# A change to a kernel

A Trainium2 kernel in raw Bass. Each change is traced through the code before it is run; then its result is given, and at the end why.

## The inputs

From the reference program:

~~~python
D_MODEL = 1024
BATCH = 1
SEQ = 256
DEPTH = 1
GRID_W = 64
CTX_LEN = 256
HEAD_DIM = 64
A_HEADS = 8
A_KV_HEADS = 2
A_GROUP = A_HEADS // A_KV_HEADS
A_WIDTH = A_HEADS * HEAD_DIM
B_HEADS = 4
B_V_DIM = 2 * HEAD_DIM
B_WIDTH = B_HEADS * B_V_DIM
N_BRANCH = 2
A_Q_COLS = A_HEADS * HEAD_DIM
A_KV_COLS = A_KV_HEADS * HEAD_DIM
B_QK_COLS = B_HEADS * 2 * HEAD_DIM
IN_SPLIT = [A_Q_COLS, A_KV_COLS, A_KV_COLS, B_QK_COLS, B_QK_COLS, B_WIDTH, D_MODEL, D_MODEL]
IN_COLS = sum(IN_SPLIT)
IN_OFFSETS = [int(v) for v in np.cumsum(IN_SPLIT)[:-1]]
ROPE_THETA = 10000.0
AXIS_PAIRS = HEAD_DIM // 4
Q_BLOCK = 128
N_EXPERTS = 32
TOP_K = 4
D_EXPERT = D_MODEL
SWIGLU_LIMIT = 7.0
SWIGLU_ALPHA = 1.702
MOE_BLOCK = 128
N_MOD = 6
EPS = 1e-6
SUBLN_EPS = 1e-5
DEPTH_2 = 2
N_MIXERS = 4
F32 = jnp.float32
OUT_SCALE = 0.5
A_HEADS_2 = 4
A_DQK = 128
A_DV = 256
A_CHUNK = 64
A_IN = 2 * A_HEADS_2 * A_DQK + 2 * A_HEADS_2 * A_DV + 2 * A_HEADS_2
B_HEADS_2 = 8
B_DH = 128
B_BLOCK = 256
def setup_inputs(seed=0):
    out = dict(first_inputs(seed))
    for name, value in second_inputs(seed + 1).items():
        if name != "x":
            out[name + "_2"] = value
    return out
def setup_inputs(seed=0):
    import zlib
    import numpy as np
    out = dict(_drawn_inputs(seed))
    spreads = {}
    factors = {'norm_attn': 4.703,
     'q_norm_a': 8.0,
     'k_norm_a': 8.0,
     'q_norm_b': 7.121,
     'k_norm_b': 7.069,
     'lambda_q1': 4.512,
     'lambda_q2': 8.0,
     'lambda_k2': 4.711,
     'subln_b': 4.081,
     'router_b': 4.101,
     'b_gate': 8.0,
     'b_up': 8.0,
     'b_down': 8.0,
     'norm_mix_2': 4.642,
     'norm_ffn_2': 5.021,
     'a_g_out_2': 8.0,
     'b_g_q_2': 8.0,
     'b_g_k_2': 8.0}
    for name, (base, spread) in spreads.items():
        noise = np.random.default_rng([zlib.crc32(name.encode()), seed]).standard_normal(out[name].shape)
        drawn = base * np.exp(spread * noise) if base else spread * noise
        out[name] = jnp.asarray(drawn.astype(out[name].dtype))
    for name, factor in factors.items():
        out[name] = (out[name] * factor).astype(out[name].dtype)
    return out
~~~

## The kernel

This version passes the check below. Parts that the changes do not touch are left out, as marked.

~~~python
from contextlib import ExitStack
import math
import numpy as np
import concourse.bass as bass
import concourse.mybir as mybir
F32 = mybir.dt.float32
F32R = mybir.dt.float32r
I32 = mybir.dt.int32
ALU = mybir.AluOpType
ACT = mybir.ActivationFunctionType
AX = mybir.AxisListType.X
T = 256
D = 1024
KT = 8
NE = 32
EPS = 1e-6
NEG = -1e30
LAM_INIT = 0.8 - 0.6 * math.exp(0.0)
DFF = 2816
FK = DFF // 128
SLOT = 4096
NSLOT = 6
CAP = 64
LIMIT = CAP
ARENA = 20800
PCOL = {}
_at = 0
for _name, _n in (("norm_attn", 8), ("qna", 1), ("kna", 1), ("qnb", 1), ("knb", 1), ("subln", 1),
                  ("norm_mlp", 8), ("c2", 16), ("b_ada", 96), ("b_gate", 256), ("b_up", 256),
                  ("norm_mix", 16), ("norm_ffn", 16), ("a_g_out", 8), ("gq", 1), ("gk", 1),
                  ("lam", 4), ("bi", 1), ("bf", 1)):
    PCOL[_name] = _at
    _at += _n
NP = _at
CCOL = {}
_at = 0
for _name, _n in (("ident", 128), ("ones", 128), ("e1", 63), ("e2", 62), ("r1", 128), ("r2", 128), ("swp", 128),
                  ("cos1", 256), ("sin1", 256), ("mask0", 256), ("mask1", 256), ("inv", 1), ("iota", 128), ("sel2", 2)):
    CCOL[_name] = _at
    _at += _n
NCC = _at
def shape_constants():
    c = np.zeros((128, NCC), np.float32)
    def put(name, a):
        c[:, CCOL[name]:CCOL[name] + a.shape[1]] = a
    i = np.arange(128)
    put("ident", np.eye(128, dtype=np.float32))
    put("ones", np.ones((128, 128), np.float32))
    put("e1", np.tile(np.arange(63) == 31, (128, 1)).astype(np.float32))
    put("e2", (np.arange(62)[None, :] == 30 + i[:, None] // 64).astype(np.float32))
    r = np.zeros((128, 128), np.float32)
    r[i[1::2], i[0::2]] = -1.0
    r[i[0::2], i[1::2]] = 1.0
    put("r1", r)
    r = np.zeros((128, 128), np.float32)
    r[i[16:32], i[0:16]] = -1.0
    r[i[0:16], i[16:32]] = 1.0
    put("r2", r)
    put("swp", ((i[:, None] + 64) % 128 == i[None, :]).astype(np.float32))
    n = np.arange(T)
    inv = (1.0 / (np.float32(10000.0) ** (np.arange(16, dtype=np.float32) / np.float32(16)))).astype(np.float32)
    ang = np.concatenate([(n // 64).astype(np.float32)[:, None] * inv,
                          (n % 64).astype(np.float32)[:, None] * inv], axis=1)
    pair = (i % 64) // 2
    put("cos1", np.cos(ang.astype(np.float64)).astype(np.float32).T[pair])
    put("sin1", np.sin(ang.astype(np.float64)).astype(np.float32).T[pair])
    for q in range(2):
        put(f"mask{q}", np.where(n[None, :] <= i[:, None] + 128 * q, 0.0, NEG).astype(np.float32))
    iv = np.zeros(128, np.float32)
    half = (np.float32(500000.0) ** (-np.arange(16, dtype=np.float32) * np.float32(2.0 / 32))).astype(np.float32)
    iv[0:16] = half
    iv[16:32] = half
    put("inv", iv[:, None])
    put("sel2", (i[:, None] % 32 == np.arange(2)[None, :]).astype(np.float32))
    put("iota", np.tile(np.arange(128, dtype=np.float32) % CAP, (128, 1)))
    return c
class Queue:
    def __init__(self, sem):
        self.sem, self.n, self.items, self.met = sem, 0, [], {}
    def _waits(self, needs):
        top = {}
        def walk(x):
            if x is None:
                return
            if isinstance(x, list):
                for y in x:
                    walk(y)
                return
            k = id(x[0])
            if x[1] > self.met.get(k, 0) and x[1] > top.get(k, (None, 0))[1]:
                top[k] = x
        for x in needs:
            walk(x)
        for k, x in top.items():
            self.met[k] = x[1]
        return list(top.values())
    def __call__(self, fn, *needs):
        self.n += 1
        self.items.append((self._waits(needs), fn, self.sem, 1))
        return (self.sem, self.n)
    def dma(self, fn, sem, count, *needs):
        self.items.append((self._waits(needs), fn, sem, 16))
        return (sem, count)
    def last(self):
        return (self.sem, self.n)
    def wait(self, *needs):
        self.items.append((self._waits(needs), None, None, 0))
    def replay(self, eng):
        self.play(eng, self.items)
    def play(self, eng, items):
        for waits, fn, sem, inc in items:
            for s, v in waits:
                eng.wait_ge(s, v)
            if sem == "fork":
                flag, within, beyond = fn
                count = eng.value_load(flag, min_val=0, max_val=T)
                with eng.If(count <= inc):
                    self.play(eng, within)
                with eng.Else():
                    self.play(eng, beyond)
            elif sem == "pad":
                eng.sem_inc(self.sem, inc)
            elif fn is not None:
                fn(eng).then_inc(sem, inc)
class Ring:
    def __init__(self, aps):
        self.aps, self.free = aps, [(k, []) for k in range(len(aps))]
    def take(self):
        assert self.free, "no buffer of the ring is free"
        k, readers = self.free.pop(0)
        return k, self.aps[k], readers
    def give(self, k, *readers):
        self.free.append((k, list(readers)))
def pipeline(gens, width):
    gens, active = list(gens), []
    while gens or active:
        if gens and len(active) < width:
            active.append(gens.pop(0))
        still = []
        for g in active:
            try:
                next(g)
                still.append(g)
            except StopIteration:
                pass
        active = still
def build(nc, A, stage=99):
    with ExitStack() as ctx:
        def sb(name, shape, dt=F32):
            return ctx.enter_context(nc.sbuf_tensor(name, shape, dt))
        def sem(name):
            return ctx.enter_context(nc.semaphore(name))
        pe, dve, act, pool, sp = (Queue(sem(f"s_{n}")) for n in ("pe", "dve", "act", "pool", "sp"))
        con = sb("con", [128, NCC])
        par = sb("par", [128, NP])
        xT = sb("xT", [128, KT, T])
        bdn = sb("bdn", [NE, D])
        rw = sb("rw", [128, KT, NE])
        rb = sb("rb", [128, NE])
        wgt = sb("wgt", [128, KT, 8])
        pos = sb("pos", [128, T], I32)
        small = sb("small", [128, 640])
        ringt = sb("ring", [128, NSLOT, SLOT])
        mod = sb("mod", [128, 96])
        rsn = sb("rsn", [128, T])
        smcol = sb("smcol", [128, 256])
        PS = [ctx.enter_context(nc.psum_tensor(f"ps{i}", [128, 512], F32)) for i in range(8)]
        s_ld = sem("s_ld")
        s_ldp = sem("s_ldp")
        s_ldx = sem("s_ldx")
        s_slot = [sem(f"s_slot{i}") for i in range(NSLOT)]
        s_out = sem("s_out")
        s_brow = sem("s_brow")
        def C(name, w=128, p=128):
            return con[0:p, CCOL[name]:CCOL[name] + w]
        def P(name, j=0, w=1, p=128):
            return par[0:p, PCOL[name] + j:PCOL[name] + j + w]
        def load(dst, src, sem=None):
            sem = sem or s_ld
            nld[id(sem)] = nld.get(id(sem), 0) + 16
            return act.dma(lambda e: e.dma_start(dst, src), sem, nld[id(sem)])
        nld = {}
        at = [0]
        rest = ctx.enter_context(ExitStack())
        nph = [0]
        def lay(*parts):
            rest.close()
            nph[0] += 1
            left = ARENA - sum(int(np.prod(p[1:])) for p in parts)
            out = [rest.enter_context(nc.sbuf_tensor(f"part{nph[0]}_{i}", list(p), F32R)) for i, p in enumerate(parts)]
            at[:] = [0, rest.enter_context(nc.sbuf_tensor(f"arena{nph[0]}", [128, left], F32)), left]
            return out
        lay()
        def alloc(cols, p=128):
            a = at[1][0:p, at[0]:at[0] + cols]
            at[0] += cols
            assert at[0] <= at[2], at[0]
            return a
        def alloc3(k, n, p=128):
            return alloc(k * n, p).rearrange("p (k n) -> p k n", k=k)
        smat = [0]
        def tiny(cols, p=128):
            a = small[0:p, smat[0]:smat[0] + cols]
            smat[0] += cols
            assert smat[0] <= 640, smat[0]
            return a
        def phase(*parts):
            ends = [pe.last(), dve.last(), act.last(), pool.last()]
            for q in (pe, dve, act, pool):
                q.wait(ends)
            smat[0] = 0
            return lay(*parts)
        ctxT = alloc3(KT, T)
        load(par[:, :], A["par"], s_ldp)
        ldp = load(con[:, :], A["con"], s_ldp)
        load(xT[:, :, :], A["xT"].rearrange("(k p) n -> p k n", p=128), s_ldx)
        ldx = load(ctxT[:, :, :], A["ctxT"].rearrange("(k p) n -> p k n", p=128), s_ldx)
        load(bdn[:, :], A["b_down"][0])
        load(rw[:, :, :], A["router_w"][0].rearrange("(k p) n -> p k n", p=128))
        load(rb[:, :], A["router_b"].partition_broadcast(128) if False else A["router_b"].broadcast_to([128, NE]))
        load(wgt[:, :, :], A["a_w_in"][0].rearrange("(k p) n -> p k n", p=128)[:, :, 3072:3080])
        ldr = load(pos[:, :], A["positions"].broadcast_to([128, T]))
        slot_n = [0] * NSLOT
        slots = Ring([ringt[:, i, :] for i in range(NSLOT)])
        class Slot:
            def __init__(self, key, src, k, n, ends=None):
                self.key = key
                self.k, ap, free = slots.take()
                self.ap = ap[:, 0:k * n].rearrange("p (k n) -> p k n", k=k)
                for dst, src in ([(self.ap, src)] if ends is None else ends(self.ap)):
                    slot_n[self.k] += 16
                    self.tok = sp.dma(lambda e, dst=dst, src=src: e.dma_start(dst, src), s_slot[self.k],
                                      slot_n[self.k], free)
            def done(self, *toks):
                slots.give(self.k, *toks)
        early = []
        def wcols(w, c0, n=512, k0=0, k=8, ahead=False):
            key = (w.tensor.name, w.offset, c0, n, k0, k)
            if early and not ahead:
                assert early[0].key == key, (early[0].key, key)
                return early.pop(0)
            slot = Slot(key, w.rearrange("(k p) n -> p k n", p=128)[:, k0:k0 + k, c0:c0 + n], k, n)
            if ahead:
                early.append(slot)
            return slot
        queues = [pe, dve, act, pool, sp]
        def fork(flag, t_flag, limit, within, beyond, extra):
            base = [(q.n, dict(q.met)) for q in queues]
            state = (list(bank.free), list(slots.free), list(slot_n), list(early), list(extra.free))
            ends, bodies, left = [], [], []
            kept = [q.items for q in queues]
            for body in (within, beyond):
                bank.free, slots.free, slot_n[:], early[:], extra.free = (list(x) for x in state)
                for q, (n, met) in zip(queues, base):
                    q.n, q.met, q.items = n, dict(met), []
                body()
                ends.append([q.n for q in queues])
                bodies.append([q.items for q in queues])
                left.append(([k for k, _ in slots.free], list(slot_n), [(x.k, x.key) for x in early]))
            assert left[0] == left[1]
            for i, q in enumerate(queues):
                q.n = max(e[i] for e in ends)
                for e, items in zip(ends, bodies):
                    if e[i] < q.n:
                        items[i].append(([(q.sem, e[i])], None, "pad", q.n - e[i]))
                q.items, q.met = kept[i], dict(base[i][1])
                if bodies[0][i] or bodies[1][i]:
                    q.wait(t_flag)
                    q.items.append(([], (flag, bodies[0][i], bodies[1][i]), "fork", limit))
            end = [q.last() for q in (pe, dve, act)]
            bank.free = [(k, end) for k in range(8)]
            slots.free = [(k, end) for k, _ in slots.free]
            return end
        bank = Ring([p[:, :] for p in PS])
        def mms(out, pairs, *needs, each=None):
            pairs = list(pairs)
            if each is not None and pe.met.get(id(each[-1][0]), 0) < each[-1][1]:
                for i, ((l, r), t) in enumerate(zip(pairs, each)):
                    m = pe(lambda e, i=i, l=l, r=r: e.matmul(out, l, r, start=i == 0, stop=i == len(pairs) - 1,
                                                             skip_group_check=True), t, *needs)
                return m
            def go(e):
                for i, (l, r) in enumerate(pairs):
                    m = e.matmul(out, l, r, start=i == 0, stop=i == len(pairs) - 1, skip_group_check=True)
                return m
            return pe(go, *needs)
        def tt(q, out, a, b, op, *needs):
            return q(lambda e: e.tensor_tensor(out, a, b, op), *needs)
        def ts(q, out, a, s1, s2, op0, op1, *needs):
            if op1 is None:
                return q(lambda e: e.tensor_scalar(out, a, s1, None, op0), *needs)
            return q(lambda e: e.tensor_scalar(out, a, s1, s2, op0, op1), *needs)
        def stt(out, a, s, b, op0, op1, *needs, acc=None):
            if acc is None:
                return dve(lambda e: e.scalar_tensor_tensor(out, a, s, b, op0, op1), *needs)
            return dve(lambda e: e.scalar_tensor_tensor(out, a, s, b, op0, op1, accum_out=acc), *needs)
        def af(out, a, func, *needs, **kw):
            return act(lambda e: e.activation(out, a, func, **kw), *needs)
        def inv_rms(out, ss_ps, ss_tok, n, eps, free):
            a = ts(dve, out, ss_ps, 1.0 / n, eps, ALU.mult, ALU.add, ss_tok, free)
            b = af(out, out, ACT.Sqrt, a)
            c = dve(lambda e: e.reciprocal(out, out), b)
            return c, a
        def norm_full(src, src_tok, rs, sqb, free):
            s = af(sqb[:, :, :], src, ACT.Square, src_tok, free)
            b, ps, fr = bank.take()
            m = mms(ps[:, 0:T], [(C("ones"), sqb[:, k, :]) for k in range(KT)], s, ldp, fr)
            t, used = inv_rms(rs, ps[:, 0:T], m, D, EPS, free)
            bank.give(b, used)
            return t
        class SumSquares:
            def __init__(self, ring):
                self.ring, self.n, self.pend = ring, 0, None
                self.b, self.ps, self.fr = bank.take()
            def chunk(self, c, t):
                k, s, f = self.ring.take()
                t = af(s[:, 0:T], xT[:, c, :], ACT.Square, t, f)
                self.flush()
                self.pend = (k, s, t)
            def flush(self):
                if self.pend is not None:
                    k, s, t = self.pend
                    first, last, out = self.n == 0, self.n == KT - 1, self.ps[:, 0:T]
                    self.m = pe(lambda e: e.matmul(out, C("ones"), s[:, 0:T], start=first, stop=last,
                                                   skip_group_check=True), t, self.fr)
                    self.ring.give(k, self.m)
                    self.n, self.pend = self.n + 1, None
            def finish(self):
                self.flush()
                assert self.n == KT
                t, used = inv_rms(rsn[:, :], self.ps[:, 0:T], self.m, D, EPS, None)
                bank.give(self.b, used)
                return t
# ... lines 334 to 340 left out
        T_ = {}
        scr = Ring([alloc(512) for _ in range(6)])
# ... lines 343 to 345 left out
            def go(e):
                for r in range(2):
                    for g in range(4):
                        m = e.matmul(ps[32 * g:32 * g + 32, :], c32[:, g + 4 * r, :], w.ap[:, g + 4 * r, :],
                                     start=r == 0, stop=r == 1, skip_group_check=True)
                return m
# ... lines 352 to 359 left out
            def go2(e):
                for j in range(4):
                    m = e.matmul(ps2[:, 2 * j:2 * j + 2], rows[:, 128 * j:128 * j + 128], C("sel2", 2),
                                 start=True, stop=True, skip_group_check=True)
                return m
# ... lines 365 to 375 left out
        def M(part, k, who=0):
            j = 2 * (8 * part + k) + who
            return mod[:, j:j + 1]
# ... lines 379 to 384 left out
        def modulated(src, dst, rs, t_rs, gcol, shcol, t_g, scr):
            out = []
            for k in range(KT):
                n, buf, fr = scr.take()
                a = stt(buf[:, 0:T], src[:, k, :], gcol(k), rs, ALU.mult, ALU.mult, t_rs, t_g, fr)
                b = af(dst[:, k, :], buf[:, 0:T], ACT.Identity, a, bias=shcol(k))
                scr.give(n, b)
                out.append(b)
            return out
# ... lines 394 to 406 left out
            def __init__(self, n, per, div, eps):
                self.left, self.n, self.per, self.div, self.eps = n, n, per, div, eps
                self.b, self.ps, self.fr = bank.take()
            def add(self, row, sq, *needs):
                e1 = C("e1", 63)[:, 31 - row:63 - row] if self.per == 1 else C("e2", 62)[:, 30 - row:62 - row]
                first, self.left = self.left == self.n, self.left - 1
                last = self.left == 0
                ps = self.ps
                self.m = pe(lambda e: e.matmul(ps[0:32, 0:T], e1, sq, start=first, stop=last, skip_group_check=True),
                            self.fr, ldp, *needs)
                return self.m
            def finish(self, scale=None):
                assert self.left == 0
                self.k, rs, fs = scr.take()
                self.rs = rs[0:32, 0:T]
                r = self.rs
                t = ts(dve, r, self.ps[0:32, 0:T], 1.0 / self.div, self.eps, ALU.mult, ALU.add, self.m, fs)
                bank.give(self.b, t)
                t = af(r, r, ACT.Sqrt, t)
                t = dve(lambda e: e.reciprocal(r, r), t)
                if scale is not None:
                    t = ts(dve, r, r, scale, None, ALU.mult, None, t)
                self.tok = t
            def spread(self, row, out, *needs):
                rs, w = self.rs, 128 // self.per
                def go(e):
                    for r in range(self.per):
                        m = e.matmul(out[w * r:w * r + w, :], C("ident")[0:32, row + r:row + r + 1].to_broadcast([32, w]),
                                     rs, start=True, stop=True, skip_group_check=True)
                    return m
                return pe(go, self.tok, *needs)
            def close(self, *toks):
                scr.give(self.k, *toks)
# ... lines 440 to 476 left out
        def mixed(*lists):
            out = []
            for j in range(max(len(x) for x in lists)):
                out += [x[j] for x in lists if j < len(x)]
            return out
# ... lines 482 to 492 left out
        def value_chunk(w, c0, n, j, dst, key, done=False):
            h, tk, q = four[j]
            b, ps, fr = bank.take()
            m = mms(ps[:, 0:n], [(h[:, k, 128 * q:128 * q + 128], w.ap[:, k, c0:c0 + n]) for k in range(KT)],
                    w.tok, tk, fr)
            if done:
                w.done(m)
            yield
            T_[key, j] = af(dst, ps[:, 0:n], ACT.Copy, m)
            bank.give(b, T_[key, j])
            yield
# ... lines 504 to 541 left out
        PT = Ring([alloc3(4, T), sq[:, 0:4, :], sq[:, 4:8, :]])
        smn = [0]
        def smc():
            smn[0] = (smn[0] + 1) % 64
            return smcol[:, 4 * smn[0]:4 * smn[0] + 4]
# ... lines 547 to 565 left out
        def turn(p, tp, n, pt, qt, ftok):
            b, ps, fr = bank.take()
            def go(e):
                for j in range(n // 128):
                    mm = e.transpose(ps[:, 128 * j:128 * j + 128], p[:, 128 * j:128 * j + 128], C("ident"))
                return mm
            m = pe(go, tp, fr, ldp)
            src = ps[:, 0:n].rearrange("p (j q) -> p j q", q=128)
            t = af(pt[:, 0:n // 128, 128 * qt:128 * qt + 128], src, ACT.Copy, m, ftok)
            bank.give(b, t)
            return m, t
        def last_of(gen):
            r = None
            for r in gen:
                if r is None:
                    yield
            return r
# ... lines 583 to 659 left out
        NB = Norms(4, 1, 128, 1e-5)
# ... lines 661 to 706 left out
        def moe(t_x, following):
# ... lines 708 to 720 left out
            for q in range(2):
                b, ps, fr = bank.take()
                m = mms(ps[:, 0:NE], [(h2[:, k, 128 * q:128 * q + 128], rw[:, k, :]) for k in range(KT)], t_h, fr)
                L, E_, G, Q, R_ = (tiny(NE) for _ in range(5))
# ... lines 725 to 751 left out
            most = alloc(NE, 1)
            flag = alloc(4, 1).bitcast(I32)[:, 0:1]
            posK = tiny(64).rearrange("p (q e) -> p q e", q=2)
            t_cnt = dve(lambda e: e.tensor_tensor_scan(cnt, mT, mT, 0.0, ALU.add, ALU.bypass), tm)
# ... lines 756 to 764 left out
            bank.give(b, t, t_pos)
            t_flag = dve(lambda e: e.tensor_copy(flag, most[:, 0:1]), t)
            Wg, Wu, Wd = A["w_gate"][0], A["w_up"][0], A["w_down"][0]
            order = [(Wg, 0), (Wu, 0), (Wg, 4), (Wu, 4), (Wd, 0), (Wd, 4)]
# ... lines 769 to 772 left out
            act.dma(lambda e: e.dma_start(brow[0:NE, 0, :], A["b_gate"][0]), s_brow, 16, t_z)
            t_br = act.dma(lambda e: e.dma_start(brow[0:NE, 1, :], A["b_up"][0]), s_brow, 32)
            assert len(bank.free) == 8
            before = [r for _, r in bank.free]
            Y = [PS[4 + c // 2][:, T * (c % 2):T * (c % 2) + T] for c in range(8)]
# ... lines 778 to 786 left out
                    def go(e, ps=ps, q=q, g=g):
                        for j in range(4):
                            m = e.transpose(ps[:, 128 * j:128 * j + 128],
                                            h2[:, 4 * g + j, 128 * q:128 * q + 128], C("ident"))
                        return m
                    m = pe(go, t_h, fr)
                    t_tok = af(htok[:, q, 512 * g:512 * g + 512], ps, ACT.Copy, m)
                    bank.give(b, t_tok)
            mark = at[0]
            def finish(m):
                ss = SumSquares(scr)
                for c in range(8):
                    ss.chunk(c, stt(xT[:, c, :], Y[c], M(5, c), xT[:, c, :], ALU.mult, ALU.add, m))
                ss.finish()
                for args in following:
                    wcols(*args, ahead=True)
            def swiglu(out, ps, gsl, usl, ex, f, m, s, fs, scale_by, free):
                n = gsl.stop - gsl.start
                g, u = s[:, 0:n], s[:, T:T + n]
                t1 = ts(dve, g, ps[:, gsl], P("b_gate", 8 * ex + f), 7.0, ALU.add, ALU.min, m, fs)
                t2 = ts(dve, u, ps[:, usl], P("b_up", 8 * ex + f), 7.0, ALU.add, ALU.min, m, fs)
                t3 = af(out, g, ACT.Sigmoid, t1, free, scale=1.702)
                t4 = ts(dve, u, u, -7.0, 1.0, ALU.max, ALU.add, t2)
                if scale_by is not None:
                    t4 = tt(dve, u, u, scale_by[0], ALU.mult, t4, scale_by[1])
                t5 = tt(dve, g, g, u, ALU.mult, t4, t3)
                return tt(dve, out, out, g, ALU.mult, t5), t2
            def routed():
                at[0] = mark
                xgs = Ring([alloc3(KT, CAP) for _ in range(2)])
                aTs = Ring([alloc3(KT, CAP) for _ in range(2)])
                ygs = Ring([alloc(512) for _ in range(2)])
                PwTs = Ring([alloc(T) for _ in range(2)])
                Ss = Ring([alloc(6 * CAP) for _ in range(2)])
                guss = Ring([alloc3(3, D, CAP) for _ in range(2)])
                def select(ex):
                    kS_, S, fS = Ss.take()
                    for q in range(2):
                        t1 = ts(dve, S[:, CAP * q:CAP * q + CAP], C("iota", CAP), posK[:, q, ex:ex + 1], None,
                                ALU.is_equal, None, t_pos, fS)
                    for q in range(2):
                        t2 = ts(dve, S[:, 2 * CAP * (q + 1):2 * CAP * (q + 2)], C("iota"), posK[:, q, ex:ex + 1],
                                Gs[q][0][:, ex:ex + 1], ALU.is_equal, ALU.mult, t_pos, fS)
                    return kS_, S, t1, t2
                def gather(kS_, S, t1, t2):
                    kx, xg, fx = xgs.take()
                    kp, PwT, fp = PwTs.take()
                    b, ps, fr = bank.take()
                    def go(e):
                        for j in range(KT):
                            for q in range(2):
                                m = e.matmul(ps[:, CAP * j:CAP * j + CAP], htok[:, q, 128 * j:128 * j + 128],
                                             S[:, CAP * q:CAP * q + CAP], start=q == 0, stop=q == 1,
                                             skip_group_check=True)
                        return m
                    m = pe(go, t1, t_tok, fr)
                    t = af(xg[:, :, :], ps.rearrange("p (j s) -> p j s", j=KT), ACT.Copy, m, fx)
                    bank.give(b, t)
                    b2, ps2, fr2 = bank.take()
                    def go2(e):
                        for q in range(2):
                            m = e.transpose(ps2[:, 128 * q:128 * q + 128], S[:, 2 * CAP * (q + 1):2 * CAP * (q + 2)],
                                            C("ident"))
                        return m
                    m = pe(go2, t2, fr2)
                    tp = af(PwT, ps2[:, 0:T], ACT.Copy, m, fp)
                    bank.give(b2, tp)
                    Ss.give(kS_, m)
                    return kx, xg, t, kp, PwT, tp
                def gate_up(ex, xg, t_xg):
                    two = [bank.take() for _ in range(2)]
                    sel = C("ident")[:, ex:ex + 1].to_broadcast([128, CAP])
                    def bias(e):
                        for h in range(2):
                            for r in range(2):
                                m = e.matmul(two[h][1][CAP * r:CAP * r + CAP, :], sel, brow[:, r, 512 * h:512 * h + 512],
                                             start=True, stop=False, skip_group_check=True)
                        return m
                    pe(bias, t_br, [x[2] for x in two])
                    for kh in range(2):
                        w = [wcols(W[ex], 0, 1024, 4 * kh, 4) for W in (Wg, Wu)]
                        def go(e, w=w, kh=kh):
                            for k in range(4):
                                for h in range(2):
                                    for r in range(2):
                                        m = e.matmul(two[h][1][CAP * r:CAP * r + CAP, :], xg[:, 4 * kh + k, :],
                                                     w[r].ap[:, k, 512 * h:512 * h + 512], start=False,
                                                     stop=kh == 1 and k == 3, skip_group_check=True)
                            return m
                        m = pe(go, [x.tok for x in w], t_xg)
                        for x in w:
                            x.done(m)
                    return two, m
                def act_of(two, m):
                    kg, gus, fg = guss.take()
                    out = []
                    for h in range(2):
                        sl = slice(512 * h, 512 * h + 512)
                        g, u, sg = gus[:, 0, sl], gus[:, 1, sl], gus[:, 2, sl]
                        ps = two[h][1]
                        t1 = ts(dve, g, ps[0:CAP, :], 7.0, None, ALU.min, None, m, fg)
                        t2 = ts(dve, u, ps[CAP:2 * CAP, :], 7.0, -7.0, ALU.min, ALU.max, m, fg)
                        bank.give(two[h][0], t1, t2)
                        t3 = af(sg, g, ACT.Sigmoid, t1, fg, scale=1.702)
                        t4 = stt(u, u, 1.0, g, ALU.add, ALU.mult, t2, t1)
                        out.append(tt(dve, u, u, sg, ALU.mult, t4, t3))
                    return kg, gus, out
                def down(ex, kg, gus, t_act):
                    kaT, aT, fa = aTs.take()
                    b, ps, fr = bank.take()
                    def turn_act(e, h):
                        for j in range(4 * h, 4 * h + 4):
                            m = e.transpose(ps[:, CAP * j:CAP * j + CAP], gus[:, 1, 128 * j:128 * j + 128],
                                            C("ident", CAP, CAP))
                        return m
                    m0 = pe(lambda e: turn_act(e, 0), t_act[0], fr)
                    m1 = pe(lambda e: turn_act(e, 1), t_act[1])
                    guss.give(kg, m1)
                    t = af(aT[:, :, :], ps.rearrange("p (j s) -> p j s", j=KT), ACT.Copy, m1, fa)
                    bank.give(b, t)
                    b, ps2, fr = bank.take()
                    for kh in range(2):
                        wd = wcols(Wd[ex], 0, 1024, 4 * kh, 4)
                        def go(e, wd=wd, kh=kh):
                            for k in range(4):
                                for h in range(2):
                                    m = e.matmul(ps2[CAP * h:CAP * h + CAP, :], aT[:, 4 * kh + k, :],
                                                 wd.ap[:, k, 512 * h:512 * h + 512], start=kh == 0 and k == 0,
                                                 stop=kh == 1 and k == 3, skip_group_check=True)
                            return m
                        m = pe(go, wd.tok, t, fr)
                        wd.done(m)
                    aTs.give(kaT, m)
                    ky, yg, fy = ygs.take()
                    t = af(yg, ps2, ACT.Copy, m, fy)
                    bank.give(b, t)
                    return ky, yg, t
                def put_back(ex, ky, yg, t_yg, kp, PwT, t_pw):
                    def go(e):
                        for c in range(4):
                            for h in range(2):
                                m = e.matmul(Y[4 * h + c], yg[CAP * h:CAP * h + CAP, 128 * c:128 * c + 128],
                                             PwT[CAP * h:CAP * h + CAP, :], start=False, stop=ex == NE - 1,
                                             skip_group_check=True)
                        return m
                    m = pe(go, t_yg, t_pw)
                    ygs.give(ky, m)
                    PwTs.give(kp, m)
                    return m
                nxt = gather(*select(0))
                owed = None
                for ex in range(NE):
                    kx, xg, t_xg, kp, PwT, t_pw = nxt
                    if ex + 1 < NE:
                        sel = select(ex + 1)
                    two, m = gate_up(ex, xg, t_xg)
                    xgs.give(kx, m)
                    kg, gus, t_act = act_of(two, m)
                    if owed is not None:
                        put_back(*owed)
                    if ex + 1 < NE:
                        nxt = gather(*sel)
                    ky, yg, t_yg = down(ex, kg, gus, t_act)
                    owed = (ex, ky, yg, t_yg, kp, PwT, t_pw)
                finish(put_back(*owed))
            def dense():
                at[0] = mark
                acts = Ring([alloc3(KT, T)])
                wb = Ring([alloc(T), alloc(T)])
                for ex in range(NE):
                    ka, ac, fa = acts.take()
                    b, bt, fb = bank.take()
                    m = mms(bt[:, 0:T], [(C("ident")[0:NE, ex:ex + 1].to_broadcast([NE, 128]), wT)], tw, fb)
                    kw, wbt, fw = wb.take()
                    t_wb = af(wbt, bt[:, 0:T], ACT.Copy, m, fw)
                    bank.give(b, t_wb)
                    toks = []
                    w = [wcols(W[ex], 0, 1024, k0, 4) for W, k0 in order[0:4]]
                    for f in range(8):
                        b, ps, fr = bank.take()
                        for r in range(2):
                            m = mms(ps[:, T * r:T * r + T], [(w[2 * (k // 4) + r].ap[:, k % 4, 128 * f:128 * f + 128],
                                                              h2[:, k, :]) for k in range(KT)], [x.tok for x in w], fr)
                        ks, s, fs = scr.take()
                        t, used = swiglu(ac[:, f, :], ps, slice(0, T), slice(T, 2 * T), ex, f, m, s, fs, (wbt, t_wb), fa)
                        bank.give(b, used)
                        scr.give(ks, t)
                        toks.append(t)
                    for x in w:
                        x.done(m)
                    wb.give(kw, t)
                    for kh in range(2):
                        wd = wcols(Wd[ex], 0, 1024, 4 * kh, 4)
                        def go(e, wd=wd, kh=kh, ac=ac, last=ex == NE - 1):
                            for k in range(4):
                                for c in range(8):
                                    m = e.matmul(Y[c], wd.ap[:, k, 128 * c:128 * c + 128], ac[:, 4 * kh + k, :],
                                                 start=False, stop=last and kh == 1 and k == 3, skip_group_check=True)
                            return m
                        m = pe(go, wd.tok, toks, mY)
                        wd.done(m)
                    acts.give(ka, m)
                finish(m)
            return fork(flag, t_flag, LIMIT, routed, dense, scr)
        if stage >= 2:
            Wa = A["a_w_in"][0]
            t_x = moe(t_x, [(Wa, 512 * i) for i in range(6)] if stage >= 3 else [])
        def normed(t_x, gname, layer):
            u = alloc3(KT, T)
            return u, [stt(u[:, k, :], xT[:, k, :], P(gname, 8 * layer + k), rsn[:, :], ALU.mult, ALU.mult, t_x)
                       for k in range(KT)]
        def ffn(t_x, layer):
            nonlocal scr
            up, wp = phase((128, 2, KT, T), (128, 4, 2, 512))
            u, t_u = normed(t_x, "norm_ffn", layer)
            scr = Ring([alloc(512) for _ in range(5)])
            g = alloc3(FK, T)
            pieces = Ring([wp[:, i, :, :] for i in range(4)])
            def halves(hi, lo, x, t, *needs):
                t1 = af(hi, x, ACT.Copy, t, *needs)
                t2 = tt(dve, lo, x, hi.bitcast(F32), ALU.subtract, t, t1, *needs)
                return t1, t2
            t_up = [halves(up[:, 0, k, :], up[:, 1, k, :], u[:, k, :], t_u[k])[1] for k in range(KT)]
            W = A["ffn_w_in"][layer].rearrange("(k p) (h n) -> p k h n", p=128, h=2)
            tg = []
            def turn_in(s, sides):
                acts = []
                for q in range(2):
                    b, ps, m = sides[q]
                    ks, sg, fs = scr.take()
                    t = af(sg[:, 0:T], ps[:, 0:T], ACT.Silu, m, fs)
                    t = tt(dve, sg[:, T:2 * T], ps[:, T:2 * T], sg[:, 0:T], ALU.mult, t)
                    bank.give(b, t)
                    acts.append((ks, sg, t))
                yield
                b, ps2, fr = bank.take()
                def go(e):
                    for j in range(2):
                        for q in range(2):
                            m = e.transpose(ps2[:, T * j + 128 * q:T * j + 128 * q + 128],
                                            acts[q][1][:, T + 128 * j:T + 128 * j + 128], C("ident"))
                    return m
                m = pe(go, acts[0][2], acts[1][2], fr)
                scr.give(acts[0][0], m)
                scr.give(acts[1][0], m)
                t = dve(lambda e: e.tensor_copy(g[:, 2 * s:2 * s + 2, :], ps2.rearrange("p (j n) -> p j n", j=2)), m)
                bank.give(b, t)
                tg.append(t)
                yield
            owed = None
            for s in range(11):
                w = Slot(None, None, 8, 512, lambda ap, s=s: [
                    (ap[:, :, T * h:T * h + T], W[:, :, h, 256 * s:256 * s + 256]) for h in range(2)])
                banks = [bank.take() for _ in range(2)]
                done = []
                for k in range(KT):
                    kp, pc, fp = pieces.take()
                    t1, t2 = halves(pc[:, 0, :], pc[:, 1, :], w.ap[:, k, :], w.tok, fp)
                    done += [t1, t2]
                    def go(e, k=k, pc=pc, banks=banks):
                        for q in range(2):
                            for i, (a, b) in enumerate(((0, 0), (0, 1), (1, 0))):
                                m = e.matmul(banks[q][1], up[:, a, k, 128 * q:128 * q + 128], pc[:, b, :],
                                             start=k == 0 and i == 0, stop=k == KT - 1 and i == 2,
                                             skip_group_check=True)
                        return m
                    m = pe(go, t1, t2, t_up[k], [x[2] for x in banks])
                    pieces.give(kp, m)
                    if owed is not None and k in (2, 5):
                        next(owed)
                w.done(*done)
                owed = turn_in(s, [(x[0], x[1], m) for x in banks])
            next(owed)
            next(owed)
            return project_out(A["ffn_w_out"][layer], FK, g, tg, None, last=layer == 1)
        def mlstm(t_x):
            nonlocal scr
            phase()
            u, t_u = normed(t_x, "norm_mix", 0)
            scr = Ring([alloc(512) for _ in range(6)])
            qT = alloc3(4, T)
            kT = alloc3(4, T)
            v = alloc3(2, 1024)
            so = alloc3(8, T)
            y = alloc3(KT, T)
            qkT = Ring([alloc3(2, T) for _ in range(3)])
            W = A["a_w_in"][0]
            ig, fg, tmp, F_, a_ = (alloc(T, 4) for _ in range(5))
            b, ps, fr = bank.take()
            m = mms(ps[0:4, 0:T], [(wgt[:, k, 0:4], u[:, k, :]) for k in range(KT)], t_u, fr)
            m = mms(ps[0:4, T:2 * T], [(wgt[:, k, 4:8], u[:, k, :]) for k in range(KT)])
            ti = ts(dve, ig, ps[0:4, 0:T], P("bi", p=4), None, ALU.add, None, m)
            t = ts(dve, fg, ps[0:4, T:2 * T], P("bf", p=4), None, ALU.add, None, m)
            bank.give(b, ti, t)
            t1 = stt(tmp, fg, -1.0, fg, ALU.mult, ALU.max, t)
            t1 = af(tmp, tmp, ACT.Exp, t1, scale=-1.0)
            t1 = ts(dve, tmp, tmp, 1.0, None, ALU.add, None, t1)
            t1 = af(tmp, tmp, ACT.Ln, t1)
            t = stt(fg, fg, 0.0, tmp, ALU.min, ALU.subtract, t1, t)
            t = dve(lambda e: e.tensor_tensor_scan(F_, fg, fg, 0.0, ALU.add, ALU.bypass), t)
            t_a = tt(dve, a_, ig, F_, ALU.subtract, t, ti)
            Fc = tiny(8)
            b, ps, fr = bank.take()
            for q in range(2):
                m = mms(ps[:, 4 * q:4 * q + 4], [(F_[:, 128 * q:128 * q + 128], C("ident", 4, 4))], t, fr)
            t_F = dve(lambda e, ps=ps: e.tensor_copy(Fc, ps[:, 0:8]), m)
            bank.give(b, t_F)
            tq = {}
            for which, dst in ((0, qT), (1, kT)):
                w = wcols(W, 512 * which)
                for j in range(4):
                    b, ps, fr = bank.take()
                    m = mms(ps[:, 0:T], [(w.ap[:, k, 128 * j:128 * j + 128], u[:, k, :]) for k in range(KT)],
                            w.tok, fr)
                    t = af(dst[:, j, :], ps[:, 0:T], ACT.Copy, m)
                    bank.give(b, t)
                    tq[which, j] = t
                w.done(m)
            tv = []
            for half in range(2):
                w = wcols(W, 1024 + 512 * half)
                for q in range(2):
                    b, ps, fr = bank.take()
                    m = mms(ps, [(u[:, k, 128 * q:128 * q + 128], w.ap[:, k, :]) for k in range(KT)], w.tok, fr)
                    t = af(v[:, q, 512 * half:512 * half + 512], ps, ACT.Copy, m)
                    bank.give(b, t)
                    tv.append(t)
                w.done(m)
            ow = {}
            def out_gate(j):
                if j // 4 not in ow:
                    ow[j // 4] = wcols(W, 2048 + 512 * (j // 4))
                w = ow[j // 4]
                b, ps, fr = bank.take()
                c = 128 * (j % 4)
                m = mms(ps[:, 0:T], [(w.ap[:, k, c:c + 128], u[:, k, :]) for k in range(KT)], w.tok, fr)
                if j % 4 == 3:
                    w.done(m)
                yield
                T_["o", j] = af(so[:, j, :], ps[:, 0:T], ACT.Copy, m)
                bank.give(b, T_["o", j])
                yield
            ty = []
            def head(h):
                kq, qk, fqk = qkT.take()
                b, aps, fr = bank.take()
                ma = mms(aps[:, 0:T], [(C("ident", p=4)[:, h:h + 1].to_broadcast([4, 128]), a_)], t_a, fr)
                mz = None
                if True:
                    mz = dve(lambda e: e.memset(qk[:, 1, 0:128], 0.0), fqk)
                ev = [mz]
                for q in range(2):
                    n = 128 * (q + 1)
                    b2, sp_, fr2 = bank.take()
                    ms = mms(sp_[:, 0:n], [(qT[:, h, 128 * q:128 * q + 128], kT[:, h, 0:n])], tq[0, h], tq[1, h], fr2)
                    ks, s, fs = scr.take()
                    st = smc()
                    am, w = s[:, 0:n], s[:, T:T + n]
                    t1 = tt(dve, am, aps[:, 0:n], C(f"mask{q}", n), ALU.add, ma, fs)
                    t2 = dve(lambda e, st=st, am=am: e.tensor_reduce(st[:, 0:1], am, AX, ALU.max), t1)
                    t3 = ts(dve, st[:, 1:2], st[:, 0:1], 0.0, -1.0, ALU.max, ALU.mult, t2)
                    t4 = af(w, am, ACT.Exp, t3, bias=st[:, 1:2])
                    yield
                    t5 = stt(am, sp_[:, 0:n], 128.0 ** -0.5, w, ALU.mult, ALU.mult, t4, ms, acc=st[:, 2:3])
                    bank.give(b2, t5)
                    t6 = tt(dve, st[:, 1:2], st[:, 1:2], Fc[:, 4 * q + h:4 * q + h + 1], ALU.subtract, t4, t_F)
                    t7 = af(st[:, 1:2], st[:, 1:2], ACT.Exp, t6)
                    t8 = stt(st[:, 2:3], st[:, 2:3], -1.0, st[:, 2:3], ALU.mult, ALU.max, t5)
                    t9 = tt(dve, st[:, 2:3], st[:, 2:3], st[:, 1:2], ALU.max, t7, t8)
                    t10 = dve(lambda e, st=st: e.reciprocal(st[:, 3:4], st[:, 2:3]), t9)
                    t11 = ts(dve, am, am, st[:, 3:4], None, ALU.mult, None, t10)
                    yield
                    mt, te = turn(am, t11, n, qk, q, fqk)
                    scr.give(ks, mt)
                    ev.append(te)
                bank.give(b, t1)
                yield
                b, ps, fr = bank.take()
                for c in range(2):
                    m = mms(ps[:, T * c:T * c + T],
                            [(v[:, j, 256 * h + 128 * c:256 * h + 128 * c + 128], qk[:, j, :]) for j in range(2)],
                            ev, tv, fr)
                qkT.give(kq, m)
                ks, s, fs = scr.take()
                t0 = af(y[:, 2 * h:2 * h + 2, :], ps.rearrange("p (c n) -> p c n", c=2), ACT.Copy, m)
                t = af(s, ps, ACT.Square, m, fs)
                bank.give(b, t)
                yield
                NM.add(h, s[:, 0:T], t)
                scr.give(ks, NM.add(h, s[:, T:2 * T], t))
                T_["y", 2 * h] = T_["y", 2 * h + 1] = t0
                yield
            NM = Norms(8, 1, 256, EPS)
            pipeline([g for h in range(4) for g in (out_gate(2 * h), head(h), out_gate(2 * h + 1))], 3)
            NM.finish()
            t_so = af(so[:, :, :], so[:, :, :], ACT.Sigmoid, [T_["o", j] for j in range(8)])
            pipeline([norm_chunk(y[:, j, :], NM, j // 2, P("a_g_out", j), ("y", j)) for j in range(8)], 3)
            NM.close(NM.last)
            for j in range(8):
                ty.append(tt(dve, y[:, j, :], y[:, j, :], so[:, j, :], ALU.mult, T_["y", j], t_so))
            return project_out(A["a_w_out"][0], KT, y, ty, None)
        def moba(t_x):
            nonlocal scr
            phase()
# ... lines 1191 to 1197 left out
            PT = Ring([alloc3(2, T) for _ in range(4)])
# ... lines 1199 to 1201 left out
            MAGIC = 12582912.0
# ... lines 1203 to 1216 left out
            W = A["b_w_in"][0]
            ws = [wcols(W, 512 * s) for s in range(4)]
            NQ, NK_ = Norms(8, 1, 128, EPS), Norms(8, 1, 128, EPS)
            def raws(side, dst, norms):
                return [raw_chunk(ws[2 * side + j // 4], 128 * (j % 4), u, t_u, dst[:, j, :], norms, j,
                                  ("m", side, j), j % 4 == 3) for j in range(8)]
            def normed_(side, dst, norms, gcol):
                return [norm_chunk(dst[:, j, :], norms, j, gcol, ("m", side, j), rot2) for j in range(8)]
# ... lines 1225 to 1233 left out
            def values(half, q):
                if half not in vw:
                    vw[half] = wcols(W, 2048 + 512 * half)
                w = vw[half]
                b, ps, fr = bank.take()
                m = mms(ps, [(u[:, k, 128 * q:128 * q + 128], w.ap[:, k, :]) for k in range(KT)], w.tok, fr)
                if q == 1:
                    w.done(m)
                yield
                T_["mv", half, q] = af(v[:, q, 512 * half:512 * half + 512], ps, ACT.Copy, m)
                bank.give(b, T_["mv", half, q])
                yield
# ... lines 1246 to 1289 left out
STAGE = 99
_DIRECT = ["b_down", "b_gate", "b_up", "router_w", "router_b", "w_ada", "w_in", "w_oa", "w_ob", "w_out", "w_gate", "w_up", "w_down"]
_SECOND = {"a_w_in": "a_w_in_2", "a_w_out": "a_w_out_2", "b_w_in": "b_w_in_2", "b_w_out": "b_w_out_2",
           "ffn_w_in": "ffn_w_in_2", "ffn_w_out": "ffn_w_out_2", "positions": "positions_2"}
def kernel(**inputs):
# ... lines 1295 to 1298 left out
    I = {k: _np.asarray(v) for k, v in inputs.items()}
    par = _np.zeros((128, NP), _np.float32)
    def put(name, a):
        par[0:a.shape[0], PCOL[name]:PCOL[name] + a.shape[1]] = a
    def cols(v):
        return _np.ascontiguousarray(v.reshape(-1, 128).T)
    def twice(v):
        return _np.concatenate([v, v])[:, None]
# ... lines 1307 to 1332 left out
    A = {n: nc.dram_tensor(f"in_{n}", a.shape, _mybir.dt.from_np(a.dtype), kind="ExternalInput").ap()
         for n, a in arrays.items()}
    A["out"] = nc.dram_tensor("out_0", (D, T), F32, kind="ExternalOutput").ap()
# ... lines 1336 to 1339 left out
~~~

## The check

Each version is built for the chip and then run in the instruction-level simulator with its race detector on. The run must end, and the outputs must be finite and agree with the reference within bounds. A version can fail by a data race, a semaphore race, a deadlock, NaN or inf, wrong values, a read of memory that it has not written, or a refusal by the build. The simulator fills memory that was never written with NaN and refuses most reads of bytes that still belong to an earlier tile.

## Change 1, to the kernel above

~~~diff
--- before.py
+++ after.py
@@ -21,7 +21,7 @@
 SLOT = 4096
 NSLOT = 6
 CAP = 64
-LIMIT = CAP
+LIMIT = 40
 ARENA = 20800
 PCOL = {}
 _at = 0
~~~

### Trace

1. The single hunk sets `LIMIT = 40` where it was `CAP`, that is 64. `CAP` stays 64, so every shape, ring, index constant and PSUM slice built from it is the same. `LIMIT` is printed in one use, `fork(flag, t_flag, LIMIT, routed, dense, scr)`, where it becomes the `inc` field of the "fork" item.

2. Does the build change? `fork` calls `within` and `beyond` both, whatever the limit, then asserts `left[0] == left[1]`, and pads the shorter semaphore count. None of this reads `limit`. Allocation and the instruction lists are therefore those of the passing build. Only `eng.If(count <= inc)` differs, 40 against 64, so a space or build refusal is closed.

3. Could the engines take different arms? Each queue waits on `t_flag` before `value_load(flag, ...)`, and all read the same word with the same constant. They agree.

4. Which arm runs? The flag holds `most`, apparently the largest expert load. 256 tokens times 4 choices over 32 experts gives a mean of 32. With an even router the spread is about 5, so the largest of 32 loads lies near 43, and router biases scaled by 4.101 push it up. A maximum in 41..64 is likely, and it now moves from `routed` to `dense`. At 40 or below `routed` runs with 64 slots and nothing changes; above 64 `dense` already ran.

5. Does `dense` compute the same function? For expert 0, `bt` gets row 0 of `wT` broadcast to 128 partitions; `swiglu` forms min(g+b,7), clamps u to [-7,7], adds 1, multiplies by the weight, by g and by the sigmoid. `routed` computes the same with bias by matmul. Expert 15 and expert 31 repeat this, and `stop` falls on the last `kh`. The bias columns `P("b_gate", 8 * ex + f)` have 256 slots, matching 32*8; their filling lies in left-out lines of `kernel`.

6. Are dense buffers ordered? Each expert takes four slots for gate and up, then two for down: six, as `NSLOT`. `bank.give(b, used)` returns t2, the later DVE reader of `ps`, after t1. `acts.give(ka, m)` holds the single `ac` until the down matmuls end, and `fa` reaches the Sigmoid writer. `wb.give(kw, t)` follows the last multiply by `wbt`. Two bank halves with separate `start` run one after the other, each group complete before the next opens. These close.

7. Semaphore counts after the arm: the shorter arm waits for its own last value, then adds the difference by "pad". The slot counts agree by the assert. No deadlock shows.

8. What waits does `routed` own that `dense` lacks? Two DMAs issued on ACT before the fork write `brow[0:NE, 0, :]` and `brow[0:NE, 1, :]` with `s_brow`, reaching 32. The only printed wait on `t_br` is in `gate_up`: `pe(bias, t_br, ...)`. `dense` has no use of `brow` and no wait on `t_br`.

9. Does a later line order those DMA writes? `phase` gathers `pe.last(), dve.last(), act.last(), pool.last()`. `act.dma` does not raise `act.n`; its completion raises `s_brow` alone. So the phase barrier does not cover it. The Trainium skill's DMA page says the ordering available is the completion semaphore; issue from ACT orders nothing about landing.

10. Are the bytes reused? `brow` is not among the `sb` tensors, so it lies most likely in the arena or a phase part; its allocation is left out. It has 2*1024 columns. `lay` closes the arena and reopens it at the same place. `mlstm` then writes u 2048, scr 3072, qT and kT 2048, v, so, y 6144, qkT 1536 and five rows of 256, about 16128 of 20800 columns; `ffn` covers parts of 8192 and about 10240 more. An overlap is likely. On the dense arm a later engine write and the `brow` DMA write then have no semaphore between them. Whether a left-out line waits on `s_brow` cannot be seen.

11. Weighing: arithmetic and build survive, and the rings close. The remaining fault is the unwaited `brow` load when `dense` is chosen, met at the first later-phase write over it. It depends on a load above 40, on the hidden placement and on no hidden wait. The forecast is a data race, with a pass if `routed` still runs.

Verdict before the run: it fails with a data race (chance of passing: 42 in 100).

### Result

The version failed with a data race.

~~~text
RaceCondition: Single-core race (core 0)
WRITE(arena3) without proper synchronization with prior op WRITE(arena2) that updates s_brow to 16, but this WRITE only waited on s_brow >= 0. The prior op is SDMA packets on HWDGE queue of Activation (qActDynamicHW) engines 0,1,2,3,4,5,6,7,8,9,10,11,12,13,14,15 (#9 on engine 0).
Prior Instruction I-1262 : ACT DMACopy wait:S[s_pool]>=2 out=[dt.float32@arena2_set+7460:[[20800, 32], [1, 1024]]] in=[dt.float32@in_b_gate_set:[[1024, 32], [1, 1024]]] queue=qActDynamicHW mode=Copy oob_is_err=True cce_op=AluOpType.bypass single_packet=False ant_dge_precooked=True  update:S[s_brow]+=16
Current Instruction I-2320 : ACT Activation wait:S[s_pe]>=888 out=[dt.float32@arena3_set+7168:[[20800, 128], [1, 512]]] in=[dt.float32@ps2_set:[[512, 128], [1, 512]], 0, 1, 0] func=ActivationFunctionType.Copy  update:S[s_act]++1
~~~

## Trying a fix

Steps 8 to 10 found this: I-1262 is the `b_gate` load into arena2 at 7460, raising `s_brow` to 16; I-2320 writes arena3 from 7168. `dense` needs a PE wait on `t_br` (32), which the next `phase` passes on, as `gate_up` gives `routed`.

~~~diff
--- before.py
+++ after.py
@@ -957,5 +957,5 @@
                     ka, ac, fa = acts.take()
                     b, bt, fb = bank.take()
-                    m = mms(bt[:, 0:T], [(C("ident")[0:NE, ex:ex + 1].to_broadcast([NE, 128]), wT)], tw, fb)
+                    m = mms(bt[:, 0:T], [(C("ident")[0:NE, ex:ex + 1].to_broadcast([NE, 128]), wT)], tw, fb, t_br)
                     kw, wbt, fw = wb.take()
                     t_wb = af(wbt, bt[:, 0:T], ACT.Copy, m, fw)
~~~

PE meets `s_brow` at 32 in expert 0, so both loads have landed before `pe.last()` that every queue awaits at the next phase. Instruction counts, pads and space stay as they were, and both loads are issued before the fork, so no deadlock arises. The run had left `dense` without an earlier report. What remains is a value error in that arm, such as hidden bias columns, or another later race. Chance of passing: 88 in 100.

The patched version passed the check.

The run confirms that a PE wait for 32 in `dense` closes the fault; it was not run on a chip. The wait cures the race and holds expert 0's first matmul for data that `dense` never reads, giving up that overlap. "that every queue awaits at the next phase" is false: `phase` makes `pe`, `dve`, `act` and `pool` wait, not `sp`. "hidden bias columns" guessed at left-out lines.

## Why change 1 failed

The Trainium skill's DMA page says that only the completion semaphore orders a landing. With the limit at 40 the run took `dense`, which has no wait on `s_brow`. Before the change `routed` supplied that wait through `bias`; `dense` had the same gap but was evidently not taken. On a chip a late row could overwrite `v`. The loads precede 32 experts of work, and whether one is ever that late is not run.

The trace in hindsight. Steps 8 and 9 decided it: `dense` lacks the `t_br` wait, and `phase` does not count `act.dma`. The 16128-column sum of step 10 recounts correctly.

Step 3 is false in "Each queue waits on `t_flag`": the code forks only `if bodies[0][i] or bodies[1][i]`, and neither printed arm puts anything on `pool`.

Step 4 guessed the load and what the flag holds. Step 10 guessed the placement of `brow`; its allocation is left out. The message settles the placement, the overlap with the later arena and that no hidden wait orders the named pair. The patched version passed with that wait alone added, so no second fault of `dense` shows in the check.

To carry over. When a changed threshold sends a run down another arm of a fork, check that each DMA issued before the fork is waited for somewhere on the path through that arm, before the fork, inside the arm or after it, before its bytes are reused, even if the arm never reads the data.
